# A change to a kernel

A Trainium2 kernel in raw Bass. Each change is traced through the code before it is run; then its result is given, and at the end why.

## The inputs

From the reference program:

~~~python
D_MODEL = 2048
BATCH = 1
SEQ = 256
DEPTH = 1
D_MIX = D_MODEL
SSD_WIDTH = D_MIX // 2
ATT_WIDTH = D_MIX - SSD_WIDTH
SSD_HEAD_DIM = 64
SSD_HEADS = SSD_WIDTH // SSD_HEAD_DIM
SSD_GROUPS = 2
SSD_STATE = 128
SSD_CHUNK = 128
CONV_WIDTH = 4
CONV_CH = SSD_WIDTH + 2 * SSD_GROUPS * SSD_STATE
ATT_HEAD_DIM = 64
ATT_HEADS = ATT_WIDTH // ATT_HEAD_DIM
ATT_KV_HEADS = 4
ATT_GROUP = ATT_HEADS // ATT_KV_HEADS
KV_WIDTH = ATT_KV_HEADS * ATT_HEAD_DIM
CMP_BLOCK = 32
CMP_STRIDE = 16
CMP_HIDDEN = 256
SEL_BLOCK = 64
N_SELECT = 16
WINDOW = 512
Q_BLOCK = 128
N_BRANCH = 3
ROPE_THETA = 500000.0
ROPE_DIM = ATT_HEAD_DIM // 4
D_FF = -((-8 * D_MODEL) // (3 * 256)) * 256
NORM_EPS = 1e-6
NEG_INF = -1e30
FORCE_SCORE = 1e4
IN_WIDTHS = (SSD_WIDTH, CONV_CH, SSD_HEADS, ATT_WIDTH, KV_WIDTH, KV_WIDTH, KV_WIDTH, KV_WIDTH, KV_WIDTH, KV_WIDTH, ATT_HEADS * N_BRANCH)
D_IN = sum(IN_WIDTHS)
D_MIX_2 = D_MODEL
D_FOX = D_MIX_2 // 2
D_HGRN = D_MIX_2 - D_FOX
FOX_HEADS = 8
def setup_inputs(seed=0):
    out = dict(first_inputs(seed))
    for name, value in second_inputs(seed + 1).items():
        if name != "x":
            out[name + "_2"] = value
    return out
def setup_inputs(seed=0):
    import zlib
    import numpy as np
    out = dict(_drawn_inputs(seed))
    spreads = {}
    factors = {'conv_b': 2.723,
     'cmp_pe_k': 8.0,
     'g_mix_pre_2': 2.698,
     'g_hgrn_out_2': 34.892,
     'g_mix_post_2': 32.732,
     'g_ffn_pre_2': 41.439,
     'conv_b_2': 40.329,
     'g_ffn_post_2': 187.303,
     'g_ple_in_2': 189.705,
     'g_ple_post_2': 200.0}
    for name, (base, spread) in spreads.items():
        noise = np.random.default_rng([zlib.crc32(name.encode()), seed]).standard_normal(out[name].shape)
        drawn = base * np.exp(spread * noise) if base else spread * noise
        out[name] = jnp.asarray(drawn.astype(out[name].dtype))
    for name, factor in factors.items():
        out[name] = (out[name] * factor).astype(out[name].dtype)
    return out
~~~

## The kernel

This version passes the check below. Parts that the changes do not touch are left out, as marked.

~~~python
from contextlib import ExitStack
import numpy as np
import concourse.bass as bass
from concourse import mybir
F32 = mybir.dt.float32
F32R = mybir.dt.float32r
U8 = mybir.dt.uint8
ALU = mybir.AluOpType
ACT = mybir.ActivationFunctionType
AX = mybir.AxisListType
ds = bass.ds
P = 128
TOK = 256
NT = TOK // P
D = 2048
KT = D // P
# ... lines 17 to 36 left out
FF = 5632
FKT = FF // P
# ... lines 39 to 46 left out
CW = 512
SK = 2
RING = 4
NFF = FF // CW
# ... lines 51 to 56 left out
V_ATTN, V_FFN, V_GMIX, V_GFFN, V_GPLE, V_SSD, V_CB = 0, 16, 32, 48, 64, 80, 88
# ... lines 58 to 94 left out
CONV_TILES = [11, 10, 9, 8, 7, 6, 5, 4, 3, 2, 1, 0]
# ... lines 96 to 101 left out
def plan():
# ... lines 103 to 116 left out
    out, chunk, step = {}, 0, 0
    for name, chunks, kt in table:
# ... lines 119 to 124 left out
def two_blocks(nc, a, upto=99):
    G, WIDTH = plan()
    NSTEP = len(WIDTH)
    ctx = ExitStack()
    with ctx:
        def at(name, shape, dt, offset):
            size = int(np.prod(shape[1:])) * (1 if dt == U8 else 4)
            assert offset % 32 == 0 and offset + size <= nc.sbuf_usable_end, (name, offset + size)
            return nc.alloc_sbuf_tensor_at(name, shape, dt, offset=offset)
        STEP_B = SK * CW * 4
        o_ring = (nc.sbuf_base + 511) // 512 * 512
        raw = at("raw", [P, RING, SK * CW], F32, o_ring)
        whi = at("whi", [P, RING, SK * CW], F32R, o_ring + RING * STEP_B)
        wlo = at("wlo", [P, RING, SK * CW], F32R, o_ring + 2 * RING * STEP_B)
# ... lines 139 to 146 stand in the diff
        JQ = at("JQ", [P, NT, CW], F32, o_a + NT * D * 4 + 4096)
        o_c = o_a + 2 * KT * TOK * 4
        C = at("C", [P, C_N], F32, o_c)
        o_c += (C_N * 4 + 31) // 32 * 32
        MK = at("MK", [P, len(LEVELS) * P], U8, o_c)
        o_c += len(LEVELS) * P
        VT = at("VT", [P, V_N], F32, o_c)
# ... lines 154 to 160 left out
        SM = at("SM", [P, 16], F32, o_c)
# ... lines 162 to 167 left out
        o_gp = (o_c + 511) // 512 * 512
        o_b = o_gp + D * 4
# ... lines 170 to 230 left out
        def in1_home(c):
            return in1_homes[c]
        GATES = ZW[:, :, O_GATE - O_KW:O_GATE - O_KW + 3 * NH]
        DTS = ZX[:, :, CONV1:CONV1 + SSD_H]
        NM, SUM = AT[:, 96:160], AT[:, 160:224]
        FH = at("FH", [P, FKT, TOK], F32R, o_b)
# ... lines 237 to 245 stand in the diff
        SQ = Z2[:, :, O2_HF:O2_HF + W2]
        KB = Z2[:, :, O2_HG:O2_HG + W2]
        LG = [Z2[:, :, O2_V:O2_V + W2], Z2[:, :, O2_HG:O2_HG + W2]]
        o_y = (o_b + NT * D_IN2 * 4 + 511) // 512 * 512
        HQ = at("HQ", [P, NT, W2], F32, o_y)
        HKT = at("HKT", [P, NT, W2], F32, o_y + 8192)
# ... lines 252 to 255 left out
        OHG = at("OHG", [P, 8, TOK], F32R, o_a)
        OLG = at("OLG", [P, 8, TOK], F32R, o_a + 8192)
# ... lines 258 to 268 left out
        pg = ctx.enter_context(nc.psum_tensor("pg", [P, 4, CW], F32))
        pt = ctx.enter_context(nc.psum_tensor("pt", [P, 4, CW], F32))
        def sem(name):
            return ctx.enter_context(nc.semaphore(name))
        raw_landed = [sem(f"raw_landed{i}") for i in range(RING)]
        hi_ready, lo_ready, step_used = sem("hi_ready"), sem("lo_ready"), sem("step_used")
        chunk_out = [sem("chunk_out0"), sem("chunk_out1")]
# ... lines 276 to 282 left out
        ss1, root, rstd_ready = sem("ss1"), sem("root"), sem("rstd_ready")
# ... lines 284 to 302 left out
        yd_sum, st_sum, st_ready, yo_sum, z_silu, ys_ready = (
            sem("yd_sum"), sem("st_sum"), sem("st_ready"), sem("yo_sum"), sem("z_silu"), sem("ys_ready"))
        xt_out = sem("xt_out")
        q_turned, q_out, cs_sum, cs_ready, cs_exp = sem("q_turned"), sem("q_out"), sem("cs_sum"), sem("cs_ready"), sem("cs_exp")
        pc_ready, pc_turned, pct_ready, s_scaled = sem("pc_ready"), sem("pc_turned"), sem("pct_ready"), sem("s_scaled")
        gates, roped, k_turned, k_out = sem("gates"), sem("roped"), sem("k_turned"), sem("k_out")
# ... lines 309 to 316 stand in the diff
        fp_turned, fp_out, fo_sum, fo_out = sem("fp_turned"), sem("fp_out"), sem("fo_sum"), sem("fo_out")
        hg_ln, hg_sig, hg_lf = sem("hg_ln"), sem("hg_sig"), sem("hg_lf")
        hc_sum, hc_out, hq_turned, hq_out, hk_turned, hk_out = (
            sem("hc_sum"), sem("hc_out"), sem("hq_turned"), sem("hq_out"), sem("hk_turned"), sem("hk_out"))
        lv_diff, lv_exp, lv_mul, lv_sum = sem("lv_diff"), sem("lv_exp"), sem("lv_mul"), sem("lv_sum")
# ... lines 322 to 325 left out
        ident = C[:, C_ID:C_ID + P]
# ... lines 327 to 330 left out
        def in1_bank(c, t):
            return pg[:, (2 * c + t) % 3, :]
        misc = pg[:, 3, :]
# ... lines 334 to 339 left out
        def bc(ap, *shape):
            return ap.to_broadcast([P, *shape])
        def chunks_read(eng, n):
            for t in range(NT):
                eng.wait_ge(chunk_out[t], n)
# ... lines 345 to 357 left out
        def _(sp):
# ... lines 359 to 365 left out
            def chunk(w, c0, width, j0, j1, s, d):
                for j in range(j0, j1):
                    n = s + j
                    if n >= RING:
                        sp.wait_ge(lo_ready, n - RING + 1 + d)
                    src = a[w][0, j * SK * P:(j + 1) * SK * P, ds(c0, width)].rearrange("(k p) n -> p k n", p=P)
                    dst = raw[:, n % RING, 0:SK * width].rearrange("p (k n) -> p k n", k=SK)
                    load(dst, src, raw_landed[n % RING])
# ... lines 374 to 413 left out
        def _(pool):
# ... lines 415 to 434 left out
            def load_w1(w, dst, i, step):
                pool.wait_ge(step_used, step)
# ... lines 437 to 445 left out
            def rope(z):
                for t in range(NT):
# ... lines 448 to 458 left out
                    pool.tensor_tensor(x2, RK[:, 2], RK[:, 3], ALU.add).then_inc(k_rot, 1)
                    rot[0] += 1
                    pool.wait_ge(k_rot, rot[0])
            if upto >= 2:
# ... lines 463 to 471 left out
                pool.wait_ge(step_used, 22)
# ... lines 473 to 490 left out
                pool.wait_ge(step_used, 60)
                load(PIN[:], a["p_2"][0, 0].rearrange("(t p) d -> p t d", p=P), p_landed)
            if upto >= 10:
                pool.wait_ge(f_lo, NFF)
                load(GP[:], a["final_norm_w"].partition_broadcast(P), gain_landed)
                pool.wait_ge(step_used, G["down1"]["end"])
# ... lines 497 to 499 left out
            if upto >= 18:
                pool.wait_ge(f_lo, 2 * NFF)
# ... lines 502 to 505 left out
        def _(act):
            A = nc.scalar.activation
            chain = [0]
            no = lambda *_: None
# ... lines 510 to 514 left out
            def split(n, d=0, w=None):
# ... lines 516 to 518 left out
                act.wait_ge(raw_landed[n % RING], 16 * (n // RING + 1) + d * (16 // RING))
                if n >= RING:
                    act.wait_ge(step_used, n - RING + 1 + d)
                A(whi[:, n % RING, 0:w], raw[:, n % RING, 0:w], ACT.Copy).then_inc(hi_ready, 1)
# ... lines 523 to 542 left out
            def evac_copy(dst, g, scale=1.0):
                def f(c, dc, used):
                    b = 2 * ((g["C"] + c) % 2)
                    w = g["chunks"][c][2]
                    if c == 0 and isinstance(dc, int) and g["C"] in norms:
                        act.wait_ge(rstd_ready, norms[g["C"]])
# ... lines 549 to 585 left out
            def prep(p, cols, hi, c, kt0=0):
                for g in (2 * c, 2 * c + 1):
                    act.wait_ge(turned, quarters(p) + g + 1)
                    src = pt[:, g % 4, :].rearrange("p (k n) -> p k n", k=2)
                    for k in range(2):
                        kt = 2 * g + k
# ... lines 592 to 597 left out
            def silu(k0, k1):
                act.wait_ge(cv_sum, 12 - k0)
                A(XC[:, k0:k1, :], XC[:, k0:k1, :], ACT.Silu).then_inc(cv_act, 1)
            def conv_tap(i):
                kt = CONV_TILES[i]
                act.wait_ge(cv_turned, i + 1)
                act.wait_ge(vec_ready, 4)
                A(XC[:, kt, :], conv_place(i), ACT.Identity, bias=VT[:, V_CB + kt:V_CB + kt + 1],
                  scale=VT[:, V_CW + 3 * CK1 + kt:V_CW + 3 * CK1 + kt + 1]).then_inc(cv_first, 1)
            def z_gate(i):
                chunks_read(act, Z_IN + i)
                z = ZZ[:, :, i * CW:(i + 1) * CW]
                A(z, z, ACT.Silu).then_inc(z_silu, 1)
            def x_back(i):
# ... lines 612 to 615 left out
                A(XT[:, :, (1 - i) * CW:(2 - i) * CW], pt[:, 0:2, :], ACT.Copy).then_inc(xt_out, 1)
            def dt_exps():
                act.wait_ge(dt_u, 1)
                A(SD[:, 2:4, :], SD[:, 2:4, :], ACT.Exp, scale=-1.0).then_inc(dt_exp, 1)
# ... lines 620 to 642 left out
            def states():
                act.wait_ge(st_sum, 1)
                A(STA[:], pt[:, 2:4, :], ACT.Copy).then_inc(st_ready, 1)
            def hid_silu():
                act.wait_ge(hid_sum, 1)
                A(HT_[0:60, :], pt[0:60, 0, :], ACT.Silu).then_inc(hid_act, 1)
            def hid_out():
                act.wait_ge(hid_turned, 1)
                hid = pt[:, 1, 0:256].rearrange("p (b c) -> p b c", c=64)
                A(HK[:], hid[:, 0:2, 0:60], ACT.Copy).then_inc(hid_act, 1)
# ... lines 653 to 664 left out
            def q_copy(n):
# ... lines 666 to 671 left out
                A(dst, src, ACT.Copy).then_inc(q_out, 1)
            def k_copy(b):
                act.wait_ge(k_turned, b + 1)
                A(KTT[:, b], pt[:, 2:4, :].rearrange("p b (c n) -> p (b c) n", n=TOK), ACT.Copy).then_inc(k_out, 1)
# ... lines 676 to 682 left out
            def pc_copy(n):
                act.wait_ge(pc_turned, n + 1)
                if n == 0:
                    act.wait_ge(consts_set, 3)
                    A(PCT[:, 0].rearrange("p t k n -> p (t k n)"), pt[:, 2, :], ACT.Copy).then_inc(pct_ready, 1)
                else:
                    A(PCT[:, 1, n - 1].rearrange("p k n -> p (k n)"), misc[:, 0:TOK], ACT.Copy).then_inc(pct_ready, 1)
# ... lines 690 to 697 left out
            def p_copy(v, kb):
# ... lines 699 to 701 left out
                A(PT[:, v % 2, kb], bank4(2), ACT.Copy).then_inc(p_out, 1)
            def o_high(v):
                b, t, kv = UNITS[v]
                act.wait_ge(o_sum, v + 1)
                A(OHA[:, 2 * kv:2 * kv + 2, t * P:(t + 1) * P], pt[:, 3, 0:TOK].rearrange("p (x n) -> p x n", x=2), ACT.Copy).then_inc(o_hi, 1)
# ... lines 707 to 792 left out
            def ffn(g, hooks, between):
                N, S_ = g["N"], g["S"]
                def pair(c, d, between={}):
                    for h in range(4):
                        hooks[h](c, d)
                        for j in range(4):
                            between.get(4 * h + j, no)()
                            split(N + c * 16 + 4 * (h + 1) + j, d * 16, CW)
                pair(0, 0, between)
                with act.Fori(0, NFF - 1) as i:
                    pair(1, i)
            def down(g, hooks, evac, between={}):
                N, S_, n = g["N"], g["S"], len(g["chunks"])
                for c in range(n):
                    for j in range(S_):
                        if c == 0 and j % 4 == 0 and j // 4 < len(hooks):
                            hooks[j // 4]()
                        between.get((c, j), no)()
                        split(N + c * S_ + RING + j)
                    evac(c, 0, N + (c + 1) * S_)
            F1, F2 = G["ffn1"], G["ffn2"]
            def f1_hi(c, d):
                act.wait_ge(f_turned, c + d)
                A(FH[:, ds((d + c - 1) * 4, 4), :], pt[:, 0:2, :].rearrange("p b (c n) -> p (b c) n", n=TOK), ACT.Copy)\
                    .then_inc(f_hi, 1)
            def f1_silu(c, d):
                b = 2 * (F1["C"] % 2)
                act.wait_ge(step_used, F1["N"] + 16 * c + 8 + d * 16)
                if c:
                    chunks_read(act, F1["C"] + 2 * c + d * 2)
                else:
                    act.wait_ge(rstd_ready, 3)
# ... lines 825 to 860 stand in the diff
                act.wait_ge(fq_turned, 1)
                A(QF[:], pt[:].rearrange("p b (c n) -> p (b c) n", n=TOK), ACT.Copy).then_inc(fq_out, 1)
            def fox_log():
                act.wait_ge(lf_ready, 1)
                A(SF_[:, 16:32], SF_[:, 16:32], ACT.Exp, scale=-1.0).then_inc(lf_exp, 1)
                act.wait_ge(lf_exp, 1)
                A(SF_[:, 16:32], SF_[:, 16:32], ACT.Ln, bias=1.0).then_inc(lf_ln, 1)
            def fox_sums():
                act.wait_ge(fc_sum, 1)
                A(CB[:], pt[:].rearrange("p b (c n) -> p (b c) n", n=TOK), ACT.Copy, scale=-1.0).then_inc(fc_out, 1)
            def fox(u):
                if u < 8:
                    nk = P * (1 + FOX_UNITS[u][0])
                    act.wait_ge(fs_max, u + 1)
                    for j in range(2):
                        x = SF[:, u % 2, j, 0:nk]
                        ins = A(x, x, ACT.Exp, bias=SF_[:, 64 + 2 * u + j:65 + 2 * u + j], scale=1.0,
                                accum_out=SF_[:, 80 + 2 * u + j:81 + 2 * u + j])
                    ins.then_inc(fs_exp, 1)
                if 1 <= u < 9:
# ... lines 881 to 884 left out
                    A(PF[:, (u - 1) % 2, :, 0:t + 1, :],
                      bank4(2).rearrange("p (j k) n -> p j k n", j=2)[:, :, 0:t + 1, :], ACT.Copy).then_inc(fp_out, 1)
# ... lines 887 to 889 left out
            def hgrn_sig():
                chunks_read(act, G["in2"]["C"] + HF_IN)
                A(KB, f, ACT.Sigmoid, scale=-1.0).then_inc(hg_sig, 1)
# ... lines 893 to 895 left out
            def hgrn_sums():
                act.wait_ge(hc_sum, 1)
                A(CUM[:].rearrange("p t n -> p (t n)"), pt[:].rearrange("p b n -> p (b n)"), ACT.Copy).then_inc(hc_out, 1)
            def hgrn_q():
                act.wait_ge(hq_turned, 1)
                A(HQ[:].rearrange("p t n -> p (t n)"), pt[:].rearrange("p b n -> p (b n)"), ACT.Copy).then_inc(hq_out, 1)
# ... lines 902 to 914 left out
            def lv_copy(l):
                act.wait_ge(lv_sum, l + 2)
                b = lv_bank(l)
                if l == 0:
                    A(HX[:], pt[:, 0:2, :].rearrange("p b (h n) -> p (b h) n", n=P), ACT.Copy).then_inc(lv_copied, 1)
# ... lines 920 to 932 left out
            def ho_root():
                act.wait_ge(hn_sq, 1)
                A(HN[:, 16:32], HN[:, 0:16], ACT.Sqrt, scale=1.0 / P, bias=EPSC[:, 0:1]).then_inc(hn_root, 1)
            def hg_gate(i):
                chunks_read(act, G["in2"]["C"] + HG0_IN + i)
                x = Z2[:, :, O2_HG + i * CW:O2_HG + (i + 1) * CW]
                A(x, x, ACT.Silu).then_inc(hg_silu, 1)
# ... lines 940 to 986 left out
            for i in range(30):
                between.get(i, no)()
                split(G["out2"]["N"] + RING + i)
# ... lines 990 to 993 left out
            take_root(5, D)
            f2_in = lambda c: lambda: prep(5, lambda k: V_GFFN + k, AH, c)
            def norm_ffn2():
                act.wait_ge(h_block, 4)
                for t in range(NT):
                    ins = A(XN[:, t, :], H[:, t, :], ACT.Square, accum_out=SM[:, t:t + 1])
                ins.then_inc(ss1, 1)
                take_root(6, D)
            f2_in(0)()
            split(F2["N"] + 2)
# ... lines 1004 to 1011 stand in the diff
            g = G["down2"]
            S_ = g["S"]
            evac = evac_squares(g, 8)
            hooks = {0: lambda: f2_up(NFF, 0), 4: lambda: f2_conv_up(NFF, 0), 12: lambda: f2_hi(NFF, 0), S_ + 2: p_parts}
            for i in range(4 * S_ - 2):
                hooks.get(i, no)()
                split(g["N"] + RING + i)
# ... lines 1019 to 1022 left out
            take_root(7, D)
            if upto < 18: return
            p0, g = G["proj"], G["ple"]
            def e_copy(c):
                act.wait_ge(step_used, p0["N"] + c + 1)
                for t in range(NT):
                    A(E[:, t, c * CW:(c + 1) * CW], e_bank(c, t), ACT.Copy).then_inc(e_out, 1)
# ... lines 1030 to 1049 left out
            def gate_out(c, t):
# ... lines 1051 to 1053 left out
                else:
                    act.wait_ge(step_used, g["N"] + (c + 1) * 8)
                if c:
                    act.wait_ge(e_ready, 2 * c)
                A(GS[:, t, :], pg[:, b + t, :], ACT.Sigmoid, scale=SM[:, 4 + t:5 + t]).then_inc(chunk_out[t], 1)
# ... lines 1059 to 1062 left out
            for c in range(4):
# ... lines 1064 to 1066 left out
                if c == 0:
                    act.wait_ge(rstd_ready, 9)
# ... lines 1069 to 1080 left out
        def _(dve):
            V = nc.vector
            chain = [0]
            no = lambda *_: None
# ... lines 1085 to 1089 left out
            def split(n, d=0, w=None):
# ... lines 1091 to 1094 left out
                V.tensor_tensor(wlo[:, n % RING, 0:w], raw[:, n % RING, 0:w], whi[:, n % RING, 0:w].bitcast(F32),
                                ALU.subtract).then_inc(lo_ready, 1)
# ... lines 1097 to 1116 left out
            def evac_copy(dst, g, scaled=False):
                def f(c, dc, used):
                    b = 2 * ((g["C"] + c) % 2)
                    w = g["chunks"][c][2]
                    dve.wait_ge(step_used, used)
# ... lines 1122 to 1126 left out
                    ins.then_inc(chunk_out[1], 1)
                return f
            def evac_in1(c):
                g = G["in1"]
                w = g["chunks"][c][2]
                dve.wait_ge(step_used, 8 * (c + 1))
                V.tensor_scalar(in1_home(c)[:, 1], in1_bank(c, 1)[:, 0:w], SM[:, 5:6], None, ALU.mult).then_inc(chunk_out[1], 1)
            def evac_gained(dst, g, n0):
                def f(c, dc, used):
# ... lines 1136 to 1138 left out
                    for t in range(NT):
                        dve.wait_ge(sq_ready, n0 + 2 * c + t + 1)
                        ins = V.tensor_tensor(dst[:, t, c * CW:(c + 1) * CW], pg[:, b + t, :], GP[:, c * CW:(c + 1) * CW], ALU.mult)
                        ins.then_inc(chunk_out[t], 1)
                    if c:
                        dve.wait_ge(gained, n0 // 2 + c)
                    V.memset(SM[:, 12:13], 0.0).then_inc(gained, 1)
                return f
            def evac_add(g):
                def f(c, dc, used):
                    b = 2 * ((g["C"] + c) % 2)
                    dve.wait_ge(step_used, used)
                    for t in range(NT):
                        x = H[:, t, ds(dc * CW + c * CW, CW)]
                        V.tensor_tensor(x, pg[:, b + t, :], x, ALU.add).then_inc(chunk_out[t], 1)
# ... lines 1154 to 1161 left out
            def rstd(i, n, before=False):
                if i not in (5, 7, 9):
                    dve.wait_ge(root, i + 1)
                link(V.tensor_scalar(SM[:, 6:8], SM[:, 0:2], -0.5 / n, -0.5 * EPS, ALU.mult, ALU.add))
                dve.wait_ge(root, i + 1)
                inverse(SM[:, 4:6], SM[:, 6:8], SM[:, 2:4], SM[:, 8:10], SM[:, 10:12], SM[:, 4:6] if before else None)\
                    .then_inc(rstd_ready, 1)
                dve.wait_ge(rstd_ready, i + 1)
            def squares(i, src, junk):
                V.tensor_tensor_reduce(junk, src, src, 1.0, 0.0, ALU.mult, ALU.add, SM[:, 1:2]).then_inc(ss1, 1)
            def norm(i, src, n, junk, dst, before=False):
                squares(i, src, junk)
                rstd(i, n, before)
                if dst is not None:
                    V.tensor_scalar(dst, src, SM[:, 5:6], None, ALU.mult).then_inc(xn1, 1)
            def post_sums(n):
                dve.wait_ge(sq_ready, n)
                V.tensor_reduce(SM[:, 0:2], PS[:], AX.X, ALU.add).then_inc(ss1, 1)
# ... lines 1180 to 1191 left out
            def prep_part(p, cols, hi, lo, g):
                dve.wait_ge(a_hi, quarters(p) + g + 1)
                src = pt[:, g % 4, :].rearrange("p (k n) -> p k n", k=2)
                for k in range(2):
                    kt = 2 * g + k
# ... lines 1197 to 1199 left out
            def prep(p, cols, hi, lo, c, kt0=0):
                for g in (2 * c, 2 * c + 1):
                    dve.wait_ge(a_hi, quarters(p) + g + 1)
                    src = pt[:, g % 4, :].rearrange("p (k n) -> p k n", k=2)
                    for k in range(2):
                        kt = 2 * g + k
# ... lines 1206 to 1223 left out
            def conv(i):
                kt, src = CONV_TILES[i], conv_place(i)
# ... lines 1226 to 1246 left out
            def dt_rest():
# ... lines 1248 to 1257 left out
                V.tensor_tensor(dt2(2), dt2(4), bc(SD[:, 14, :].unsqueeze(1), 2, 16), ALU.mult).then_inc(adt_ready, 1)
# ... lines 1259 to 1264 left out
            def c_by_b():
                dve.wait_ge(cb_sum, 1)
                V.tensor_tensor(CBM[:], bank4(3), bc(C[:, C_TRI:C_TRI + P].unsqueeze(1), 4, P), ALU.mult).then_inc(cb_masked, 1)
            def decayed(n):
# ... lines 1269 to 1272 left out
                V.tensor_tensor(m, m, bc(CBM[:, 2 * t + g, :].unsqueeze(1), 8, P), ALU.mult).then_inc(m_ready, 1)
            def x_by_dt(i):
# ... lines 1275 to 1277 left out
                V.tensor_tensor(x(XD), x(XT), bc(SD[:, 0:2, 8 * g:8 * g + 8].unsqueeze(3), 2, 8, HD), ALU.mult).then_inc(xd_ready, 1)
            hd = lambda z: z.rearrange("p (h d) -> p h d", d=HD)
            def x_decayed():
                dve.wait_ge(xd_ready, 2)
                dve.wait_ge(decay_col, 1)
                V.tensor_tensor(hd(XS[:]), hd(XD[:, 0, :]), bc(SD[:, 11, :].unsqueeze(2), 16, HD), ALU.mult).then_inc(xs_ready, 1)
# ... lines 1284 to 1298 left out
            def cmp_values():
                dve.wait_ge(cmp_sum, 1)
                for h in range(NKV):
                    V.tensor_tensor(BD[:, h, :, :], bc(pt[:, 2, h * HD:(h + 1) * HD].unsqueeze(1), 4, HD),
                                    bc(C[:, C_BLK:C_BLK + 4].unsqueeze(2), 4, HD), ALU.mult).then_inc(cmp_kv, 1)
# ... lines 1304 to 1321 left out
            def cs_scores(i):
# ... lines 1323 to 1329 left out
                V.tensor_tensor(flat, flat, bc(CX[:, 0:16].unsqueeze(2), 16, NCMP), ALU.subtract).then_inc(cs_ready, 1)
# ... lines 1331 to 1342 left out
            def s_masks(u):
# ... lines 1344 to 1351 left out
                V.tensor_tensor(x[:, :, :, 0:nk], src, bc(mask, 2, 2, nk), ALU.add).then_inc(s_masked, 1)
# ... lines 1353 to 1356 left out
            def s_scale(v):
# ... lines 1358 to 1367 left out
                V.tensor_tensor(x, x, bc(co.unsqueeze(2), 4, nk), ALU.mult).then_inc(s_scaled, 1)
# ... lines 1369 to 1452 left out
            def ffn(g, hooks, between):
                N = g["N"]
                def pair(c, d, between={}):
                    for h in range(4):
                        hooks[h](c, d)
                        for j in range(4):
                            between.get(4 * h + j, no)()
                            split(N + c * 16 + 4 * (h + 1) + j, d * 16, CW)
                pair(0, 0, between)
                with dve.Fori(0, NFF - 1) as i:
                    pair(1, i)
            def down(g, hooks, evac, between={}):
                N, S_, n = g["N"], g["S"], len(g["chunks"])
                for c in range(n):
                    for j in range(S_):
                        if c == 0 and j % 4 == 0 and j // 4 < len(hooks):
                            hooks[j // 4]()
                        between.get((c, j), no)()
                        split(N + c * S_ + RING + j)
                    evac(c, 0, N + (c + 1) * S_)
            F1, F2 = G["ffn1"], G["ffn2"]
            def after(f):
                return lambda c, d: f(c, d) if c else None
            def f1_h(c, d):
                b = 2 * ((F1["C"] + 1) % 2)
                dve.wait_ge(step_used, F1["N"] + 16 * c + d * 16)
                chunks_read(dve, F1["C"] + 2 * c - 1 + d * 2)
                if c > 1 or not isinstance(d, int):
                    dve.wait_ge(f_turned, c - 1 + d)
                for t in range(NT):
                    V.scalar_tensor_tensor(HT[:, t, :], pg[:, b + t, :], SM[:, 4 + t:5 + t], SG[:, t, :], ALU.mult, ALU.mult)\
                        .then_inc(chunk_out[t], 1)
            def f1_lo(c, d):
                dve.wait_ge(f_hi, c + d)
# ... lines 1487 to 1497 stand in the diff
                    for k in range(4):
                        x = dst[:, k, 2 - j:TOK]
                        ins = V.scalar_tensor_tensor(x, src[:, k, 0:TOK - 2 + j], VT[:, ds(k0 + V_CW2 + j * 88 + k, 1)], x,
                                                     ALU.mult, ALU.add)
                    if j:
                        ins.then_inc(c_part, 1)
# ... lines 1504 to 1525 stand in the diff
                b8 = bc(BV[:, B_BF:B_BF + 8].unsqueeze(1), 2, 8)
                link(V.tensor_tensor(v.rearrange("p (t h) -> p t h", t=2), Z2[:, :, O2_F:O2_F + 8], b8, ALU.add))
                V.scalar_tensor_tensor(e, v, -1.0, v, ALU.mult, ALU.max).then_inc(lf_ready, 1)
            def fox_log():
                v, e = SF_[:, 0:16], SF_[:, 16:32]
# ... lines 1531 to 1535 left out
            def fox(u):
# ... lines 1537 to 1552 left out
                if u >= 2:
# ... lines 1554 to 1558 left out
                    V.tensor_tensor(YF[:, t, hp * 256:(hp + 1) * 256].rearrange("p (j n) -> p j n", j=2),
                                    pt[:, 3, 0:256].rearrange("p (j n) -> p j n", j=2),
                                    bc(SF_[:, 100:102].unsqueeze(2), 2, P), ALU.mult).then_inc(fo_out, 1)
# ... lines 1562 to 1574 left out
            def lv_differ(l):
                if l == 0:
# ... lines 1577 to 1583 left out
                    V.tensor_tensor(x1[:, :, 1, :], c1[:, :, 1, :], c1[:, :, 0, 63:64].to_broadcast([P, 8, 64]), ALU.add).then_inc(lv_diff, 1)
# ... lines 1585 to 1615 left out
            def lv_take(l):
# ... lines 1617 to 1624 left out
                V.copy_predicated(dst, bc(mask.unsqueeze(1), 16, n, b), src).then_inc(lv_taken, 1)
# ... lines 1626 to 1630 left out
            def ho_sums():
                dve.wait_ge(ho_out, 2)
                V.tensor_reduce(HN[:, 0:16].rearrange("p (t h) -> p t h", h=HG_N), heads(SQ), AX.X, ALU.add).then_inc(hn_sq, 1)
# ... lines 1634 to 1644 left out
            V.tensor_copy(VT[:, 0:16], pg[:, 0, 0:16]).then_inc(vec_ready, 1)
            dve.wait_ge(vec_ready, 1)
            def vectors():
# ... lines 1648 to 1652 left out
                V.tensor_tensor(g, g, VT[:, V_FIN:V_FIN + KT], ALU.mult).then_inc(vec_ready, 1)
# ... lines 1654 to 1712 left out
            f2_in = lambda c: lambda: prep(5, f2_cols, AH, AL, c)
            post_sums(8)
            rstd(5, D)
            dve.wait_ge(gained, 3)
            post_first(MIX)
            prep_part(5, f2_cols, AH, AL, 0)
            post_add(MIX, 1)
            prep_part(5, f2_cols, AH, AL, 1)
            split(F2["N"] + 2)
            f2_in(1)()
            split(F2["N"] + 3)
            post_add(MIX, 2)
            if upto < 17: return
            def last_add():
# ... lines 1727 to 1734 stand in the diff
            g = G["down2"]
            S_ = g["S"]
            evac = evac_gained(FO, g, 8)
            hooks = {0: lambda: f2_up(NFF, 0), 4: lambda: f2_conv_up(NFF, 0), 12: lambda: f2_lo(NFF, 0), S_ + 2: p_parts}
            for i in range(4 * S_ - 2):
                hooks.get(i, no)()
                split(g["N"] + RING + i)
# ... lines 1742 to 1748 left out
            rstd(7, D)
# ... lines 1750 to 1766 left out
            def e_gated(c, t):
                dve.wait_ge(chunk_out[t], p0["C"] + c + 1)
# ... lines 1769 to 1790 left out
        def _(pe):
            mm, tr = nc.tensor.matmul, nc.tensor.transpose
            no = lambda *_: None
            def step(n, d, b, kt0, w, first, last, hi=AH, lo=AL):
                pe.wait_ge(lo_ready, n + 1 + d)
                for k in range(SK):
                    wh = whi[:, n % RING, k * w:(k + 1) * w]
                    wl = wlo[:, n % RING, k * w:(k + 1) * w]
# ... lines 1799 to 1805 left out
                ins.then_inc(step_used, 1)
            def chunk(g, c, j0=0, j1=None, dc=0, dn=0, hi=AH, lo=AL, before=None):
                C_ = g["C"] + c
                w = g["chunks"][c][2]
                for j in range(j0, g["S"] if j1 is None else j1):
                    if j == 0 and (C_ >= 2 or not isinstance(dc, int)):
                        chunks_read(pe, C_ - 1 + dc)
                    if before:
                        before(j)
                    step(g["N"] + c * g["S"] + j, dn, 2 * (C_ % 2), SK * j, w, j == 0, j == g["S"] - 1, hi, lo)
# ... lines 1816 to 1822 left out
            def last_two(n, b, kt0, hi, lo):
                for t in range(NT):
                    o = pg[:, b + t, :]
                    for i in range(2):
                        if t == 0:
                            pe.wait_ge(lo_ready, n + i + 1)
                        for k in range(SK):
                            wh = whi[:, (n + i) % RING, k * CW:(k + 1) * CW]
                            wl = wlo[:, (n + i) % RING, k * CW:(k + 1) * CW]
# ... lines 1832 to 1838 left out
                    else:
                        ins.then_inc(step_used, 2)
            def step_in1(n):
                c, j = divmod(n, 8)
                w = IN1[c][1]
                pe.wait_ge(lo_ready, n + 1)
                for t in range(NT):
                    if j == 0 and c:
                        pe.wait_ge(chunk_out[1 - t], c - 1 + t)
                    o = in1_bank(c, t)[:, 0:w]
                    for k in range(SK):
                        wh = whi[:, n % RING, k * w:(k + 1) * w]
                        wl = wlo[:, n % RING, k * w:(k + 1) * w]
# ... lines 1852 to 1856 left out
                ins.then_inc(step_used, 1)
# ... lines 1858 to 1869 left out
            def first(p, src, quarter, hi, lo, g, when={0: (0, 1), 1: (2,), 3: (3,)}):
                def before(j):
                    for c in when.get(j, ()):
                        quarter(c)
                        turn(p, src, c)
                    pe.wait_ge(a_lo, quarters(p) + (min(j + 1, 4) if p == 1 else j + 1))
                chunk(g, 0, hi=hi, lo=lo, before=before)
            def last_quarter(g, p):
                def before(j):
                    if j == 2:
                        chunks_read(pe, g["C"] + 4)
                        turn(p, h_tiles, 3)
                    pe.wait_ge(a_lo, quarters(p) + j + 1)
                return before
            def turning(g, p, c):
                def before(j):
                    if j == 2:
                        chunks_read(pe, g["C"] + c)
                        turn(p, h_tiles, c - 1)
# ... lines 1889 to 2040 left out
            def conv_turn(i):
                kt, dst = CONV_TILES[i], conv_place(i)
# ... lines 2043 to 2058 left out
            def a_sums():
# ... lines 2060 to 2063 left out
                mm(misc[:, 32:48], ONES[:], SD[:, 2, :], start=True, stop=True).then_inc(acum_sum, 1)
# ... lines 2065 to 2119 left out
            def side(n):
# ... lines 2121 to 2185 left out
                if n in (110, 114, 122):
                    c = (110, 114, 122).index(n)
                    chunks_read(pe, G["out1"]["C"] + c + 1)
                    turn(2, h_tiles, c)
            F1, F2 = G["ffn1"], G["ffn2"]
            def f1_turn(c, d):
                chunks_read(pe, F1["C"] + 2 * c + d * 2)
                if c > 1 or not isinstance(d, int):
                    pe.wait_ge(f_lo, c - 1 + d)
                for k in range(4):
                    for t in range(NT):
                        ins = tr(pt[:, k // 2, (k % 2) * TOK + t * P:(k % 2) * TOK + (t + 1) * P], HT[:, t, k * P:(k + 1) * P], ident)
                ins.then_inc(f_turned, 1)
            def f1_pair(c, d):
                dc, dn = d * 2, d * 16
                if c:
                    chunk(F1, 2 * c, 0, 4, dc, dn)
                    f1_turn(c, d)
                    chunk(F1, 2 * c, 4, 8, dc, dn)
# ... lines 2205 to 2234 stand in the diff
                    f(1, i)
            def post_turns(p, hi, lo, b0, j, half):
                if j == 0:
                    pe.wait_ge(h_first, half)
                    turn_part(p, 0)
                    pe.wait_ge(h_block, b0 + 1)
                    turn_part(p, 1)
                elif j in (1, 3, 5):
                    c = (j + 1) // 2
                    pe.wait_ge(h_block, b0 + c + 1)
                    turn(p, h_tiles, c)
                pe.wait_ge(a_lo, quarters(p) + j + 1)
# ... lines 2247 to 2253 left out
            def down(g, turn_last, f0, before):
                pe.wait_ge(f_lo, f0 + NFF - 1)
                chunk(g, 0, 0, 4, hi=FH, lo=FL)
                turn_last()
                chunk(g, 0, 4, 20, hi=FH, lo=FL)
                pe.wait_ge(f_lo, f0 + NFF)
                chunk(g, 0, 20, hi=FH, lo=FL)
                for c in range(1, 4):
                    two = g is G["down2"] and c == 3
                    chunk(g, c, 0, g["S"] - 2 if two else g["S"], hi=FH, lo=FL, before=before(c))
                if two:
                    last_two(g["end"] - 2, 2 * ((g["C"] + 3) % 2), FKT - 2 * SK, FH, FL)
# ... lines 2266 to 2389 left out
            tr(pg[:, 0, 0:16], VR[0:16, 0, :], C[0:16, 0:16]).then_inc(vec_turned, 1)
# ... lines 2391 to 2406 left out
            pe.wait_ge(chunk_out[0], len(IN1))
            def out1(c, j0, j1, n0):
                def before(j):
                    side(96 + n0 + j)
                    if c == 0 and j < 4:
                        pe.wait_ge(a_lo, quarters(1) + j + 1)
# ... lines 2413 to 2451 left out
            last_two(G["out2"]["end"] - 2, 2 * ((G["out2"]["C"] + 3) % 2), 2 * SK, OHG, OLG)
            if upto < 17: return
            pairs(f2_pair)
            def turn_p(c):
                def before(j):
                    if c == 1 and j == 1:
                        pe.wait_ge(p_landed, 16)
                        for k in range(2):
                            for t in range(NT):
# ... lines 2461 to 2467 stand in the diff
            def proj(c):
                if c in (0, 3):
                    chunks_read(pe, p0["C"] - (1 if c == 0 else 0))
                n = p0["N"] + c
                pe.wait_ge(lo_ready, n + 1)
                for k in range(SK):
                    wh = whi[:, n % RING, k * CW:(k + 1) * CW]
                    wl = wlo[:, n % RING, k * CW:(k + 1) * CW]
                    for t in range(NT):
# ... lines 2477 to 2479 left out
                        mm(o, xh, wh, start=k == 0, stop=False)
                        mm(o, xh, wl, start=False, stop=False)
                        ins = mm(o, xl, wh, start=False, stop=k == SK - 1)
                ins.then_inc(step_used, 1)
# ... lines 2484 to 2545 left out
~~~

## The check

Each version is built for the chip and then run in the instruction-level simulator with its race detector on. The run must end, and the outputs must be finite and agree with the reference within bounds. A version can fail by a data race, a semaphore race, a deadlock, NaN or inf, wrong values, a read of memory that it has not written, or a refusal by the build. The simulator fills memory that was never written with NaN and refuses most reads of bytes that still belong to an earlier tile.

## Change 1, to the kernel above

~~~diff
--- before.py
+++ after.py
@@ -139,8 +139,8 @@
         o_h = o_ring + 3 * RING * STEP_B
         H = at("H", [P, NT, D], F32, o_h)
         o_a = o_h + NT * D * 4
-        AH = at("AH", [P, KT, TOK], F32R, o_a)
-        AL = at("AL", [P, KT, TOK], F32R, o_a + KT * TOK * 4)
+        A2 = at("A2", [P, 2, KT, TOK], F32R, o_a)
+        AH, AL = A2[:, 0], A2[:, 1]
         FO = at("FO", [P, NT, D], F32, o_a)
         PH = at("PH", [P, 2, TOK], F32R, o_a + NT * D * 4)
         PL = at("PL", [P, 2, TOK], F32R, o_a + NT * D * 4 + 2048)
@@ -237,9 +237,10 @@
         FL = at("FL", [P, FKT, TOK], F32R, o_b + FKT * TOK * 4)
         SG = at("SG", [P, NT, CW], F32, o_gp)
         HT = at("HT", [P, NT, CW], F32, o_gp + 4096)
-        UT = at("UT", [P, NT, CW], F32, o_gp)
+        UT = at("UT", [P, 4, TOK], F32, o_gp)
         GC = at("GC", [P, 4, TOK], F32, o_gp + 4096)
         UC = at("UC", [P, 4, TOK], F32, o_b + 2 * FKT * TOK * 4)
+        RB = at("RB", [P, TOK], F32, o_b + 2 * FKT * TOK * 4 + 4096)
         Z2 = at("Z2", [P, NT, D_IN2], F32, o_b)
         YF = Z2[:, :, 0:W2]
         YO = Z2[:, :, O2_HQ:O2_HQ + W2]
@@ -309,8 +310,9 @@
         s_sum, s_masked, s_max, s_exp = sem("s_sum"), sem("s_masked"), sem("s_max"), sem("s_exp")
         p_turned, p_out, o_sum, o_hi, o_out = sem("p_turned"), sem("p_out"), sem("o_sum"), sem("o_hi"), sem("o_out")
         f_turned, f_hi, f_lo = sem("f_turned"), sem("f_hi"), sem("f_lo")
-        c_turned, c_first, c_part, c_sum, c_silu, c_prod = (
-            sem("c_turned"), sem("c_first"), sem("c_part"), sem("c_sum"), sem("c_silu"), sem("c_prod"))
+        rb_sum, rb_out, c_in = sem("rb_sum"), sem("rb_out"), sem("c_in")
+        c_first, c_part, c_sum, c_silu, c_prod = (
+            sem("c_first"), sem("c_part"), sem("c_sum"), sem("c_silu"), sem("c_prod"))
         lf_exp, lf_ln, lf_ready = sem("lf_exp"), sem("lf_ln"), sem("lf_ready")
         fq_turned, fq_out, fk_out, fc_sum, fc_out = sem("fq_turned"), sem("fq_out"), sem("fk_out"), sem("fc_sum"), sem("fc_out")
         fs_sum, fs_max, fs_exp = sem("fs_sum"), sem("fs_max"), sem("fs_exp")
@@ -825,36 +827,38 @@
                 for t in range(NT):
                     A(SG[:, t, :], pg[:, b + t, :], ACT.Silu, scale=SM[:, 4 + t:5 + t]).then_inc(chunk_out[t], 1)
             def f2_up(c, d):
-                b = 2 * ((F2["C"] + 1) % 2)
                 act.wait_ge(step_used, F2["N"] + 16 * c + d * 16)
-                act.wait_ge(c_turned, 2 * c - 1 + d * 2)
-                A(UT[:, 0, :], pg[:, b, :], ACT.Copy, scale=SM[:, 4:5]).then_inc(chunk_out[0], 1)
                 act.wait_ge(c_sum, 2 * c - 1 + d * 2)
-                A(GC[:], GC[:], ACT.Silu).then_inc(c_silu, 1)
+                A(UT[:], pt[:, :, TOK:2 * TOK], ACT.Copy).then_inc(chunk_out[0], 1)
             def conv_first(src, dst, k0):
                 for k in range(4):
                     ins = A(dst[:, k, :], src[:, k, :], ACT.Identity, bias=VT[:, ds(k0 + V_CB2 + k, 1)],
                             scale=VT[:, ds(k0 + V_CW2 + 2 * 88 + k, 1)])
                 ins.then_inc(c_first, 1)
             def f2_conv_up(c, d):
-                act.wait_ge(c_turned, 2 * c + d * 2)
-                conv_first(pt[:, 2:4, :].rearrange("p b (c n) -> p (b c) n", n=TOK), UC, d * 4 + (c - 1) * 4 + FKT)
+                act.wait_ge(c_in, 2 * c + d * 2)
+                conv_first(UT, UC, d * 4 + (c - 1) * 4 + FKT)
+                act.wait_ge(c_sum, 2 * c - 1 + d * 2)
+                A(GC[:], GC[:], ACT.Silu).then_inc(c_silu, 1)
             def f2_gate(c, d):
-                b = 2 * (F2["C"] % 2)
                 act.wait_ge(step_used, F2["N"] + 16 * c + 8 + d * 16)
                 if c:
-                    act.wait_ge(c_turned, 2 * c + d * 2)
+                    act.wait_ge(c_sum, 2 * c + d * 2)
+                    A(UT[:], pg[:, :, TOK:2 * TOK], ACT.Copy).then_inc(chunk_out[0], 1)
                 else:
-                    act.wait_ge(rstd_ready, 7)
-                A(UT[:, 0, :], pg[:, b, :], ACT.Copy, scale=SM[:, 4:5]).then_inc(chunk_out[0], 1)
+                    b = 2 * (F2["C"] % 2)
+                    A(UT[:, 0:2, :], pg[:, b, :].rearrange("p (i n) -> p i n", i=2), ACT.Copy).then_inc(chunk_out[0], 1)
+            def f2_roots():
+                act.wait_ge(rb_sum, 1)
+                A(RB[:], pg[:, 2 * ((F2["C"] + 1) % 2), 0:TOK], ACT.Copy).then_inc(rb_out, 1)
             def f2_hi(c, d):
                 act.wait_ge(c_prod, c + d)
                 A(FH[:, ds((d + c - 1) * 4, 4), :], UC[:], ACT.Copy).then_inc(f_hi, 1)
             def f2_conv_gate(c, d):
-                act.wait_ge(c_turned, 2 * c + 1 + d * 2)
+                act.wait_ge(c_in, 2 * c + 1 + d * 2)
                 if c:
                     act.wait_ge(c_prod, c + d)
-                conv_first(pt[:, 0:2, :].rearrange("p b (c n) -> p (b c) n", n=TOK), GC, d * 4 + c * 4)
+                conv_first(UT, GC, d * 4 + c * 4)
             def after(f):
                 return lambda c, d: f(c, d) if c else None
             def fox_q():
@@ -1004,8 +1008,8 @@
             f2_in(1)()
             split(F2["N"] + 3)
             if upto < 17: return
-            ffn(F2, [after(f2_up), after(f2_conv_up), lambda c, d: (f2_gate(c, d), after(f2_hi)(c, d)), f2_conv_gate],
-                {2: f2_in(2), 4: f2_in(3), 6: norm_ffn2})
+            ffn(F2, [after(f2_up), after(f2_conv_up), lambda c, d: (f2_gate(c, d), after(f2_hi)(c, d)), after(f2_conv_gate)],
+                {2: f2_in(2), 4: f2_in(3), 6: norm_ffn2, 12: f2_roots, 14: lambda: f2_conv_gate(0, 0)})
             def p_parts():
                 act.wait_ge(p_tr, 1)
                 A(PH[:], pt[:, 3, :].rearrange("p (k n) -> p k n", k=2), ACT.Copy).then_inc(p_hi, 1)
@@ -1487,11 +1491,14 @@
                 x = FH[:, ds((d + c - 1) * 4, 4), :].bitcast(F32)
                 V.tensor_tensor(FL[:, ds((d + c - 1) * 4, 4), :], pt[:, 0:2, :].rearrange("p b (c n) -> p (b c) n", n=TOK), x, ALU.subtract)\
                     .then_inc(f_lo, 1)
+            roots = bc(RB[:].unsqueeze(1), 4, TOK)
+            def f2_whole(src, n, d):
+                dve.wait_ge(chunk_out[0], n + d * 2)
+                V.tensor_tensor(UT[:], src[:, :, 0:TOK], UT[:], ALU.add).then_inc(chunk_out[1], 1)
+                dve.wait_ge(chunk_out[1], n + d * 2)
+                V.tensor_tensor(UT[:], UT[:], roots, ALU.mult).then_inc(c_in, 1)
             def f2_up(c, d):
-                b = 2 * ((F2["C"] + 1) % 2)
-                dve.wait_ge(step_used, F2["N"] + 16 * c + d * 16)
-                dve.wait_ge(c_turned, 2 * c - 1 + d * 2)
-                V.tensor_scalar(UT[:, 1, :], pg[:, b + 1, :], SM[:, 5:6], None, ALU.mult).then_inc(chunk_out[1], 1)
+                f2_whole(pt, F2["C"] + 2 * c, d)
             def conv_rest(src, dst, k0, nth):
                 dve.wait_ge(c_first, nth)
                 for j in (1, 0):
@@ -1504,22 +1511,26 @@
                         dve.wait_ge(c_part, nth)
                 ins.then_inc(c_sum, 1)
             def f2_conv_up(c, d):
-                conv_rest(pt[:, 2:4, :].rearrange("p b (c n) -> p (b c) n", n=TOK), UC, d * 4 + (c - 1) * 4 + FKT, 2 * c + d * 2)
+                conv_rest(UT, UC, d * 4 + (c - 1) * 4 + FKT, 2 * c + d * 2)
                 dve.wait_ge(c_sum, 2 * c + d * 2)
                 dve.wait_ge(c_silu, c + d)
                 V.tensor_tensor(UC[:], UC[:], GC[:], ALU.mult).then_inc(c_prod, 1)
             def f2_gate(c, d):
-                b = 2 * (F2["C"] % 2)
-                dve.wait_ge(step_used, F2["N"] + 16 * c + 8 + d * 16)
-                if c:
-                    dve.wait_ge(c_turned, 2 * c + d * 2)
-                V.tensor_scalar(UT[:, 1, :], pg[:, b + 1, :], SM[:, 5:6], None, ALU.mult).then_inc(chunk_out[1], 1)
+                f2_whole(pg, F2["C"] + 2 * c + 1, d)
+            def f2_gate_first():
+                b = 2 * (F2["C"] % 2) + 1
+                dve.wait_ge(step_used, F2["N"] + 8)
+                dve.wait_ge(rb_out, 1)
+                two = bc(RB[:].unsqueeze(1), 2, TOK)
+                V.tensor_tensor(UT[:, 2:4, :], pg[:, b, :].rearrange("p (i n) -> p i n", i=2), two, ALU.mult).then_inc(chunk_out[1], 1)
+                dve.wait_ge(chunk_out[0], F2["C"] + 1)
+                V.tensor_tensor(UT[:, 0:2, :], UT[:, 0:2, :], two, ALU.mult).then_inc(c_in, 1)
             def f2_lo(c, d):
                 dve.wait_ge(f_hi, NFF + c + d)
                 V.tensor_tensor(FL[:, ds((d + c - 1) * 4, 4), :], UC[:], FH[:, ds((d + c - 1) * 4, 4), :].bitcast(F32), ALU.subtract)\
                     .then_inc(f_lo, 1)
             def f2_conv_gate(c, d):
-                conv_rest(pt[:, 0:2, :].rearrange("p b (c n) -> p (b c) n", n=TOK), GC, d * 4 + c * 4, 2 * c + 1 + d * 2)
+                conv_rest(UT, GC, d * 4 + c * 4, 2 * c + 1 + d * 2)
             def fox_abs():
                 chunks_read(dve, G["in2"]["C"] + F_IN)
                 v, e = SF_[:, 0:16], SF_[:, 16:32]
@@ -1727,8 +1738,8 @@
                 evac(3, 0, G["out2"]["N"] + 32)
                 dve.wait_ge(gained, 4)
                 post_add(MIX, 3)
-            ffn(F2, [after(f2_up), after(f2_conv_up), lambda c, d: (f2_gate(c, d), after(f2_lo)(c, d)), f2_conv_gate],
-                {2: f2_in(2), 3: last_add, 4: f2_in(3), 7: lambda: rstd(6, D)})
+            ffn(F2, [after(f2_up), after(f2_conv_up), after(lambda c, d: (f2_gate(c, d), f2_lo(c, d))), after(f2_conv_gate)],
+                {2: f2_in(2), 3: last_add, 4: f2_in(3), 7: lambda: rstd(6, D), 13: f2_gate_first, 15: lambda: f2_conv_gate(0, 0)})
             def p_parts():
                 dve.wait_ge(p_hi, 1)
                 V.tensor_tensor(PL[:], pt[:, 3, :].rearrange("p (k n) -> p k n", k=2), PH[:].bitcast(F32), ALU.subtract).then_inc(p_lo, 1)
@@ -2205,30 +2216,47 @@
                 else:
                     chunk(F1, 0, before=last_quarter(G["out1"], 2))
                 chunk(F1, 2 * c + 1, dc=dc, dn=dn)
-            def f2_turn(b0, nth):
-                for k in range(4):
-                    for t in range(NT):
-                        ins = tr(pt[:, b0 + k // 2, (k % 2) * TOK + t * P:(k % 2) * TOK + (t + 1) * P], UT[:, t, k * P:(k + 1) * P], ident)
-                ins.then_inc(c_turned, 1)
-            def f2_turn_up(c, d):
-                chunks_read(pe, F2["C"] + 2 * c + d * 2)
-                if c > 1 or not isinstance(d, int):
-                    pe.wait_ge(c_sum, 2 * (c - 1) + d * 2)
-                f2_turn(2, 0)
+            def f2_step(n, d, k, i, o, both, first, last):
+                kt, r, p = SK * ((n - F2["N"]) % 8) + k, n % RING, slice(k * CW + i * P, k * CW + (i + 1) * P)
+                wh, wl = whi[:, r, p], wlo[:, r, p]
+                if both:
+                    mm(o.rearrange("p (a n) -> p a n", a=2), wh, A2[:, :, kt, :], start=first, stop=False)
+                else:
+                    mm(o, wh, AH[:, kt, :], start=first, stop=False)
+                    mm(o, wh, AL[:, kt, :], start=False, stop=False)
+                return mm(o[:, 0:TOK], wl, AH[:, kt, :], start=False, stop=last)
+            def f2_chunk(c, m, d, j0=0, j1=8, before=no):
+                place = (pg, pt)[m]
+                b = 2 * (F2["C"] % 2)
+                for j in range(j0, j1):
+                    if j == 0:
+                        chunks_read(pe, F2["C"] + 2 * c + m - 1 + d * 2)
+                    before(j)
+                    n = F2["N"] + 16 * c + 8 * m + j
+                    pe.wait_ge(lo_ready, n + 1 + d * 16)
+                    for k in range(SK):
+                        for i in range(4):
+                            both = c > 0 or m > 0
+                            o = place[:, i, :] if both else pg[:, b + i // 2, (i % 2) * TOK:(i % 2 + 1) * TOK]
+                            ins = f2_step(n, d, k, i, o, both, j == 0 and k == 0 and (both or i % 2 == 0),
+                                          j == 7 and k == SK - 1 and (both or i % 2 == 1))
+                    ins.then_inc(step_used, 1)
+            def f2_roots():
+                pe.wait_ge(rstd_ready, 7)
+                chunks_read(pe, F2["C"])
+                for t in range(NT):
+                    o = pg[:, 2 * ((F2["C"] + 1) % 2), t * P:(t + 1) * P]
+                    ins = mm(o, bc(SM[:, 4 + t:5 + t], P), ident, start=True, stop=True)
+                ins.then_inc(rb_sum, 1)
             def f2_pair(c, d):
-                dc, dn = d * 2, d * 16
                 if c:
-                    chunk(F2, 2 * c, 0, 4, dc, dn)
-                    f2_turn_up(c, d)
-                    chunk(F2, 2 * c, 4, 8, dc, dn)
+                    f2_chunk(c, 0, d)
+                    f2_chunk(c, 1, d)
                 else:
-                    chunk(F2, 0, before=lambda j: post_turns(5, AH, AL, 0, j, 1))
-                chunk(F2, 2 * c + 1, 0, 4, dc, dn)
-                chunks_read(pe, F2["C"] + 2 * c + 1 + d * 2)
-                if c:
-                    pe.wait_ge(c_sum, 2 * c - 1 + d * 2)
-                f2_turn(0, 0)
-                chunk(F2, 2 * c + 1, 4, 8, dc, dn)
+                    f2_chunk(0, 0, 0, before=lambda j: post_turns(5, AH, AL, 0, j, 1))
+                    f2_chunk(0, 1, 0, 0, 3)
+                    f2_roots()
+                    f2_chunk(0, 1, 0, 3, 8)
             def pairs(f):
                 f(0, 0)
                 with pe.Fori(0, NFF - 1) as i:
@@ -2461,7 +2489,7 @@
                                 ins = tr(pt[:, 3, (2 * k + t) * P:(2 * k + t + 1) * P], PIN[:, t, k * P:(k + 1) * P], ident)
                         ins.then_inc(p_tr, 1)
                 return before
-            down(G["down2"], lambda: f2_turn_up(NFF, 0), NFF, turn_p)
+            down(G["down2"], no, NFF, turn_p)
             if upto < 18: return
             pe.wait_ge(p_lo, 1)
             p0, g = G["proj"], G["ple"]
~~~

### Trace

1. Hunks in order.
   - Layout: AH and AL become slices of `A2` [P,2,KT,TOK] at o_a.
   - `UT` becomes [P,4,TOK] at o_gp. New `RB`, 1024 bytes, sits at o_b+94208, directly after UC.
   - Semaphores: rb_sum, rb_out and c_in are added; c_turned is removed.
   - ACT: f2_up, f2_conv_up, f2_gate, f2_roots and f2_conv_gate now read pt/pg and UT; the hook tables change.
   - DVE: f2_whole, f2_up, f2_gate and f2_gate_first are new or changed; conv_rest reads UT.
   - PE: f2_turn and f2_turn_up go. f2_step, f2_chunk, f2_roots and a new f2_pair arrive. down2's `turn_last` becomes `no`.

2. Layout. AH covers o_a..+16384 and AL the next 16384, the same bytes as before. UT is 4·256·4 = 4096 bytes, up to GC at o_gp+4096. UC ends at o_b+90112+4096 = o_b+94208, where RB begins. The SBUF total cannot be formed because C_N, V_N and others are not printed; growth is at most 1 KiB. Whether another live buffer, such as PIN, occupies RB's bytes is in left-out lines.

3. Arithmetic. Does the product come out transposed as intended? The skill's tensor-engine page gives `lhsT.T @ rhs`. With `wh` [128 k, 128 channels] and `A2[:, :, kt, :]` [128 k, 2, 256], the output is 128 channels by 512 columns: hi·hi in 0:256, hi·lo in 256:512. One bank is 512 fp32, so it fits. `mm(o[:, 0:TOK], wl, AH...)` adds lo·hi. The halves are summed in f2_whole. kt = 2·((n−N)%8)+k runs 0..15, and channel i·128+p lands in UT[:, i], the index the old (b c) order gave.

4. Written-bits. For later chunks, start comes with the full 512-column matmul at j=0, k=0, one bank per i, and the rest accumulate. For chunk 0, two i share a bank: i=0 starts and clears the bank, and i=1 writes without start onto cleared columns, so it overwrites. i=1's start is False and never clears i=0's sum. Correct, by the PSUM rules.

5. Roots. `mm(o, bc(SM[:, 4+t:5+t], P), ident)` gives out[m,n] = SM[n, 4+t], the token's root on every partition. The t=1 start clears bits only, and t=0 data stays. Both operands are F32 in SBUF, with a zero-step stationary. `rstd_ready` 7 comes from rstd(6). Bank b' = 2·((C+1)%2) held out2's last chunk, and `chunks_read(pe, F2["C"])` covers its evacuation.

6. PSUM reuse, by values, with C = F2["C"], N = F2["N"].
   - (0,0) uses pg b, b+1, waiting C−1.
   - (0,1) uses all of pt, waiting C. Are preparation reads of pt finished? post_turns at j=7 waits a_lo quarters(5)+8, DVE's last preparation; DVE follows ACT's a_hi. Free.
   - (1,0) uses all of pg, waiting C+1: ACT's increment follows reading bank b. DVE's follows bank b+1 and `dve.wait_ge(rb_out, 1)`, so the roots bank is also read.
   - (1,1) waits C+2, which is up 0. Middle c=5, m=0 waits C+9, which is chunk 8, gate 4. Last c=10, m=1 waits C+20, which is chunk 19.
   - down2 chunk 0 waits C+21 (gate 10); chunk 1 waits C+22 (up 10, pt). turn_p writes pt bank 3 in chunk 1 at j=1, after that wait.

7. Bank conflict between ACT and DVE reading halves of the same banks? ACT reads 256:512 and increments chunk_out[0] to n; DVE's `dve.wait_ge(chunk_out[0], n + d*2)` precedes its read of 0:256. f2_up uses n=C+2c (chunk 2c−1), f2_gate n=C+2c+1 (chunk 2c). They match. At c=0 ACT reads bank b and DVE bank b+1, which are different.

8. UT reuse. ACT f2_up(c) waits c_sum 2c−1, the end of gate c−1's taps. f2_gate(c) waits c_sum 2c, the end of up's taps. Those are UT's last readers. The DVE add-then-multiply in place waits `chunk_out[1]` between, as the skill's vector page demands for a same-engine read-after-write. c_in counts gate 0 → 1, up(1) → 2, gate(1) → 3; ACT waits 2c and 2c+1. For d=9, c=1: 20 and 21. In the tail f2_up(11): 22.

9. GP under UT. ACT's removed `rstd_ready` 7 wait once ordered the UT write after DVE's use of GP. Now only `step_used` N+8 stands there. PE reaches it only after post_turns j=5 waits h_block 4, from `post_add(MIX, 3)`, which follows evac(3). That closes it, and also orders ACT's chunk_out[0] increment after DVE's. The pool load under `f_lo` 2·NFF follows the last UT, GC and UC uses.

10. GC and UC. Silu of GC waits c_sum 2c−1; the product waits c_silu c; the GC rewrite waits c_prod c. Does UC get overwritten while f2_lo(c) reads it? conv_up(c+1) waits c_in 2(c+1), issued by DVE after f2_lo(c) on its FIFO queue. Ordered.

11. Deadlock, first pair; split i handles step N+4+i.
    - i=3: DVE last_add, giving h_block 4.
    - i=6: ACT norm_ffn2; i=7: DVE rstd(6), which needs only that root.
    - i=8: ACT f2_gate needs step N+7, already split.
    - PE roots after step N+10 (split i=6) wait rstd_ready 7, from DVE i=7.
    - i=11: ACT's split of N+15 needs step_used N+12, after roots, which wait on nothing from ACT beyond i=6.
    - i=12: ACT copies RB; i=13: DVE needs rb_out and ACT's i=8 copy; i=14: ACT needs c_in 1; i=15: DVE needs c_first 1.
    No cycle.

12. Later pairs. ACT f2_up(1) needs step_used N+16, whose last step was split at i=11. f2_gate(1) needs N+24, with splits to N+27 done before it. PE up 1 needs chunk_out C+2 from hook 0. The tail's hooks 0, 4 and 12 follow the same pattern, and f_lo gets c=1..11, NFF increments. No stall.

13. Operand rules. f2_whole takes one PSUM input and one SBUF input; conv_rest takes two SBUF inputs starting at partition 0. All new VectorE and ScalarE writes are fp32 in SBUF. RB is written by ACT before DVE's first read through rb_out, and UT's four rows are written before c_in 1. Remaining uses of c_turned, if any, would be in left-out lines; none is printed.

14. Weighing. No fault was found in the printed lines. The riskiest new access is ACT's early UT write over GP at c=0, closed by `pe.wait_ge(h_block, b0 + c + 1)` ahead of step_used N+8. Remaining doubt lies in RB's bytes and the broadcast stationary operand. The forecast is a pass.

Verdict before the run: it passes the check (chance of passing: 78 in 100).

### Result

The version passed the check. It also gave the right result on a Trainium2 chip.

## Why change 1 passed

A near version read memory that it had not written, or went out of bounds:

~~~text
RuntimeError: Attempt to read data for sbuf tensor A2_55 (id: 12) accessed memory that's potentially conflicting with
  - AH_53 (line 133, 
~~~

From that version to this one:

~~~diff
--- before.py
+++ after.py
@@ -140,7 +140,6 @@
         H = at("H", [P, NT, D], F32, o_h)
         o_a = o_h + NT * D * 4
-        AH = at("AH", [P, KT, TOK], F32R, o_a)
-        AL = at("AL", [P, KT, TOK], F32R, o_a + KT * TOK * 4)
         A2 = at("A2", [P, 2, KT, TOK], F32R, o_a)
+        AH, AL = A2[:, 0], A2[:, 1]
         FO = at("FO", [P, NT, D], F32, o_a)
         PH = at("PH", [P, 2, TOK], F32R, o_a + NT * D * 4)
~~~

The place where this change could most easily have broken is the new operand `A2[:, :, kt, :]` in `f2_step`. It streams the high and low halves in one matmul, so it reads bytes at `o_a` that the preparation code fills through `AH` and `AL`.

`AH, AL = A2[:, 0], A2[:, 1]` keeps it right. Both names are slices of one tensor, so the writer and the reader share one allocation. Each slice is KT·TOK·4 = 16·256·4 = 16384 bytes, so the layout is unchanged.

The near version kept `AH` and `AL` as two allocations and placed `A2` over the same bytes. The addresses were equal, yet the run stopped: reading "sbuf tensor A2_55" "accessed memory that's potentially conflicting with" "AH_53". The message names the pair. That the stopping instruction is the `both` matmul of `f2_step` is likely, not printed. The rule comes from the check and the message: bytes belong to the tensor that wrote them, and an alias by offset does not inherit them.

Two other hazards are ordered by printed lines: `dve.wait_ge(chunk_out[0], n + d * 2)` keeps DVE off banks ACT is still reading, and the `c_sum` waits guard reuse of `UT`. The near version was not shown run on a chip.

The trace in hindsight. The forecast was right. 

The trace did not weigh the decisive risk, though. Step 1 records that AH and AL become slices of `A2`, step 2 checks only that the bytes are the same, and step 3 reads `A2` without asking under which name those bytes were written. Step 13 checks only for RB and UT that they are written before they are read, and step 14 ranks the GP overlap first. Steps 4, 6, 7, 8 and 11 do close the PSUM reuse, UT reuse and deadlock risks, and their counts recount correctly.

Step 9 rests partly on the bodies of `post_add` and the late pool load, which are left out. The pass, with the right result on the chip, settles the two doubts of step 14 for this version: RB's bytes and the broadcast stationary operand.

To carry over. When a change adds a wider view over SBUF bytes that other names write, check that those names are slices of the same allocation; under this check an equal offset alone does not make the read legal.
